# A change to a kernel

A Trainium2 kernel in Tile for eight cores. Each change is traced through the code before it is run; then its result is given, and at the end why.

## The inputs

From the reference program:

~~~python
D_MODEL = 1024
BATCH = 1
SEQ = 1024
DEPTH = 1
CHUNK = 64
N_MEM = 256
MEM_HEADS = 4
MEM_HEAD_DIM = D_MODEL // MEM_HEADS
MIX_WIDTH = D_MODEL
HG_WIDTH = MIX_WIDTH // 2
HG_HEADS = 4
HG_HEAD_DIM = HG_WIDTH // HG_HEADS
SB_WIDTH = MIX_WIDTH - HG_WIDTH
SB_HEADS = 8
SB_HEAD_DIM = SB_WIDTH // SB_HEADS
SB_BLOCK = 128
D_FF = 2816
IN_COLS = 4 * HG_WIDTH + 3 * SB_WIDTH
EPS = 1e-6
kernel_name = "hybrid_hgrn2_stickbreaking_macaron_layer"
_drawn_inputs = setup_float32
def setup_float32(seed: int = 0) -> dict:
    key = jax.random.key(0)
    ks = jax.random.split(key, 24)
    f32 = jnp.float32
    def w(k, shape, fan_in, gain=1.0):
        return (jax.random.normal(k, shape, f32) * (gain * fan_in ** -0.5)).astype(f32)
    def norm_gain(k, shape):
        return (1.0 + 0.02 * jax.random.normal(k, shape, f32)).astype(f32)
    return {
        "x": jax.random.normal(ks[0], (BATCH, SEQ, D_MODEL), f32),
        "mem": jax.random.normal(ks[1], (BATCH, N_MEM, D_MODEL), f32),
        "ffn1_norm": norm_gain(ks[2], (DEPTH, D_MODEL)),
        "ffn1_w_gu": w(ks[3], (DEPTH, D_MODEL, 2 * D_FF), D_MODEL),
        "ffn1_w_down": w(ks[4], (DEPTH, D_FF, D_MODEL), D_FF),
        "mix_norm": norm_gain(ks[5], (DEPTH, D_MODEL)),
        "w_in": w(ks[6], (DEPTH, D_MODEL, IN_COLS), D_MODEL),
        "hg_lb_raw": (0.5 * jax.random.normal(ks[7], (DEPTH + 1, HG_WIDTH), f32)).astype(f32),
        "hg_gnorm": norm_gain(ks[8], (DEPTH, HG_WIDTH)),
        "sb_gnorm": norm_gain(ks[9], (DEPTH, SB_WIDTH)),
        "w_out": w(ks[10], (DEPTH, MIX_WIDTH, D_MODEL), MIX_WIDTH),
        "mem_q_norm": norm_gain(ks[11], (DEPTH, D_MODEL)),
        "mem_kv_norm": norm_gain(ks[12], (DEPTH, D_MODEL)),
        "mem_w_q": w(ks[13], (DEPTH, D_MODEL, D_MODEL), D_MODEL),
        "mem_w_kv": w(ks[14], (DEPTH, D_MODEL, 2 * D_MODEL), D_MODEL),
        "mem_w_o": w(ks[15], (DEPTH, D_MODEL, D_MODEL), D_MODEL),
        "ffn2_norm": norm_gain(ks[16], (DEPTH, D_MODEL)),
        "ffn2_w_gu": w(ks[17], (DEPTH, D_MODEL, 2 * D_FF), D_MODEL),
        "ffn2_w_down": w(ks[18], (DEPTH, D_FF, D_MODEL), D_FF),
        "final_norm": norm_gain(ks[19], (D_MODEL,)),
    }
def setup_float32(seed=0):
    import zlib
    import numpy as np
    out = dict(_drawn_inputs(seed))
    spreads = {}
    factors = {'ffn1_norm': 5.357,
     'mix_norm': 2.816,
     'hg_gnorm': 8.0,
     'sb_gnorm': 14.311,
     'mem_q_norm': 8.0,
     'mem_kv_norm': 8.0,
     'ffn2_norm': 8.0,
     'final_norm': 8.052}
    for name, (base, spread) in spreads.items():
        noise = np.random.default_rng([zlib.crc32(name.encode()), seed]).standard_normal(out[name].shape)
        drawn = base * np.exp(spread * noise) if base else spread * noise
        out[name] = __import__('jax').numpy.asarray(drawn.astype(out[name].dtype))
    for name, factor in factors.items():
        out[name] = (out[name] * factor).astype(out[name].dtype)
    return out
def setup_inputs():
    return {k: jnp.asarray(v).astype(jnp.bfloat16) for k, v in setup_float32(0).items()}
~~~

## The kernel

This version passes the check below.

~~~python
from concourse import mybir
import concourse.bass as bass
from concourse.masks import make_identity
BF = mybir.dt.bfloat16
F32 = mybir.dt.float32
H = mybir.dt.float16
A = mybir.ActivationFunctionType
ALU = mybir.AluOpType
AX = mybir.AxisListType
ET = mybir.EngineType
ALL = [list(range(8))]
EPS = 1e-6
RC = 63488
R2 = RC + 15872
R3 = R2 + 49152
E0 = 33792
IN_FLIGHT = 4
def input_shard_spec():
    return {"hg_lb_raw": (None, ("core_a", "core_b"))}
def kernel(tc, ins, outs):
    nc = tc.nc
    with (
        tc.sbuf_pool(name="P", bufs=1) as P,
        tc.sbuf_pool(name="R", bufs=1) as R,
        tc.psum_pool(name="PSA", bufs=2) as PSA,
        tc.psum_pool(name="PSM", bufs=4) as PSM,
        tc.psum_pool(name="PST", bufs=2) as PST,
        tc.manual_schedule(engines={ET.Pool, ET.SP, ET.Activation, ET.DVE, ET.PE}),
    ):
        body(tc, nc, ins, outs[0], P, R, PSA, PSM, PST)
def body(tc, nc, ins, out, P, R, PSA, PSM, PST):
    V, S, G, T = nc.vector, nc.scalar, nc.gpsimd, nc.tensor
    pid = nc.sync.partition_id()
    flight = []
    def rt(shape, dt, off, name):
        return R.tile(shape, dt, name=name, offset=off)
    def mm():
        return PSM.tile([128, 512], F32, name="mm")
    def acc():
        return PSA.tile([128, 512], F32, name="acc")
    def trp(dt=H):
        return PST.tile([128, 8, 128], dt, name="tr")
    def after(a, b):
        tc.add_manual_dep(a.ins, b.ins.name,
                          mybir.DependencyInfo(mybir.DependencyClass.Sync, mybir.DependencyReason.DATA),
                          reason="bounded queue")
    def load(o, i):
        ins_ = nc.sync.dma_start(out=o, in_=i)
        if len(flight) >= IN_FLIGHT + 4:
            after(ins_, flight[-IN_FLIGHT])
        flight.append(ins_)
        return ins_
    def copy(eng, o, i):
        if eng is S:
            S.activation(o, i, A.Copy)
        else:
            eng.tensor_copy(o, i)
    def bc(ap, n):
        return ap.unsqueeze(2).to_broadcast([ap.shape[0], ap.shape[1], n])
    def mid_bc(ap, n, m):
        return ap.unsqueeze(1).to_broadcast([ap.shape[0], n, m])
    def bcast(cc, dst, src, sem, kind="rearrange", pattern="R p S f -> S p R f"):
        cc.remote_dma_broadcast_einops(dst[0:src.shape[0]], src[:], remote_sem=sem, **{kind: pattern})
    r1 = rt([128, 8, 256], H, RC, "r1")
    r2 = rt([128, 8, 96], H, RC + 4096, "r2")
    qT = rt([128, 8, 128], H, RC + 5632, "qT")
    kT = rt([128, 8, 128], H, RC + 7680, "kT")
    vr = rt([128, 8, 64], H, RC + 9728, "vr")
    fr = rt([128, 8, 128], H, RC + 10752, "fr")
    qr = rt([128, 8, 128], H, RC + 12800, "qr")
    ir = rt([128, 8, 64], H, RC + 14848, "ir")
    kva = P.tile([128, 8, 512], H, name="kva")
    osr = P.tile([128, 8, 64], H, name="osr")
    ohr = P.tile([128, 8, 64], H, name="ohr")
    x3 = ins["x"][0].rearrange("(t p) c -> t p c", p=128)
    xall = rt([128, 8, 1024], BF, 0, "xall")
    xs = [xall[:, t, :] for t in range(8)]
    gpid = nc.gpsimd.partition_id()
    wg1 = rt([128, 8, 704], BF, 32768, "wg1")
    wg1h = wg1[:].bitcast(H)
    wgv = ins["ffn1_w_gu"][0].rearrange("(k p) (two c) -> p k two c", p=128, two=2)
    vrow = rt([46, 128], BF, 55808, "vrow")
    S.dma_start(out=xs[0], in_=x3[0])
    S.dma_start(out=vrow[0:8, :], in_=ins["ffn1_norm"][0].rearrange("(k p) -> k p", p=128))
    S.preload_act_table_set("silu_and_others")
    for kh in range(2):
        ks = slice(4 * kh, 4 * kh + 4)
        for two in range(2):
            load(wg1[:, ks, 256 * two:256 * two + 256], wgv[:, ks, two, bass.ds(pid * 256, 256)])
    for t in range(1, 8):
        load(xs[t], x3[t])
    for two in range(2):
        load(wg1[:, :, 512 + 96 * two:608 + 96 * two], wgv[:, :, two, bass.ds(pid * 96 + 2048, 96)])
    zer = P.tile([128, 128], BF, name="zer")
    V.memset(zer[:], 0.0)
    warm = P.tile([128, 512], BF, name="hT")
    V.memset(warm[:], 0.0)
    def keep_warm(n, rhs):
        ps = mm()
        for _ in range(n):
            T.matmul(ps[:], zer[:], rhs, start=True, stop=True)
    keep_warm(5, warm[:])
    ident = P.tile([128, 128], BF, name="ident")
    make_identity(nc, ident[:])
    ident_h = P.tile([128, 128], H, name="ident_h")
    V.tensor_copy(ident_h[:], ident[:])
    ident2 = P.tile([128, 128], BF, name="ident2")
    V.tensor_scalar(ident2[:], ident[:], 2.0, None, op0=ALU.mult)
    onesf = P.tile([128, 128], F32, name="onesf")
    V.memset(onesf[:], 1.0)
    ones_b = P.tile([1, 128], BF, name="ones_b")
    V.memset(ones_b[:], 1.0)
    epst = P.tile([128, 1], F32, name="epst")
    V.memset(epst[:], EPS)
    mhalf = P.tile([128, 8], F32, name="mhalf")
    V.memset(mhalf[:], -0.5)
    def pow_rstd(dst):
        V.tensor_scalar(dst, dst, 1.0 / 1024, EPS, op0=ALU.mult, op1=ALU.add)
        G.tensor_tensor(dst, dst, mhalf[:, 0:dst.shape[1]], op=ALU.pow)
    for t_ in (qT, kT):
        G.memset(t_[64:128, :, :], 0.0)
    for i, n in enumerate(("mix_norm", "mem_q_norm", "mem_kv_norm", "ffn2_norm")):
        G.dma_start(out=vrow[8 * i + 8:8 * i + 16, :], in_=ins[n][0].rearrange("(k p) -> k p", p=128))
    G.dma_start(out=vrow[40:44, :], in_=ins["sb_gnorm"][0].rearrange("(k p) -> k p", p=128))
    G.dma_start(out=vrow[44:46, :], in_=ins["hg_lb_raw"][:, :])
    grow = rt([1, 512], BF, 56576, "grow")
    G.dma_start(out=grow[:], in_=ins["hg_gnorm"][0:1, :])
    vps = trp(BF)
    T.transpose(vps[:, 0, 0:8], vrow[0:8, :], ident[0:8, 0:8])
    vt0 = P.tile([128, 8], F32, name="vt0")
    V.tensor_copy(vt0[:], vps[:, 0, 0:8])
    cc1 = tc.collective(replica_groups=ALL,
                        shared_outs=[t[:] for t in (r1, r2, kva, fr, vr, qr, ir, ohr, osr)] + [qT[0:64], kT[0:64]], sems=9)
    with cc1 as cc:
        s_r1, s_r2, s_kv, s_f, s_sb, s_q, s_iv, s_oh, s_os = cc.sems
        ss1 = P.tile([128, 8], F32, name="ss1")
        sqj = P.tile([128, 1024], BF, name="sqj")
        a1 = rt([128, 8, 256], H, 44032, "a1")
        a2 = rt([128, 8, 96], H, 48128, "a2")
        sil = P.tile([128, 512], H, name="sil")
        xT = []
        def prep(t):
            S.activation(sqj[:], xs[t], A.Square, accum_out=ss1[:, t:t + 1])
            xt = rt([128, 8, 128], BF, 16384 + 2048 * t, f"xT{t}")
            ps = trp(BF)
            for k in range(8):
                T.transpose(ps[:, k, :], xs[t][:, k * 128:(k + 1) * 128], ident[:])
            copy(V, xt[:], ps[:])
            xT.append(xt)
            if t:
                pow_rstd(ss1[:, t:t + 1])
        def gate_mm(t, c0, w, between=None):
            ps = mm()
            for k in range(8):
                if k == 4 and between is not None:
                    between()
                T.matmul(ps[:, 0:2 * w], xT[t][:, k, :], wg1h[:, k, c0:c0 + 2 * w], start=(k == 0), stop=(k == 7))
            so = (t % 2) * 256
            S.activation(sil[:, so:so + w], ps[:, 0:w], A.Silu, scale=ss1[:, t:t + 1])
            return ps
        def gate_mul(t, ps, a, w):
            so = (t % 2) * 256
            V.scalar_tensor_tensor(a[:, t, :], ps[:, w:2 * w], ss1[:, t:t + 1], sil[:, so:so + w],
                                   op0=ALU.mult, op1=ALU.mult)
        prep(0)
        keep_warm(2, warm[:])
        for k in range(8):
            V.tensor_scalar(wg1h[:, k, 0:512], wg1[:, k, 0:512], vt0[:, k:k + 1], None, op0=ALU.mult)
        pow_rstd(ss1[:, 0:1])
        mem = rt([128, 2, 1024], BF, 49664, "mem")
        memh = mem[:].bitcast(H)
        mT = [P.tile([128, 8, 128], H, name="xr0"), P.tile([128, 8, 128], H, name="mT1")]
        wd1 = []
        wdv = ins["ffn1_w_down"][0].rearrange("(n two p) c -> n p two c", p=128, two=2)
        for n in range(11):
            w = rt([128, 2, 1024], BF, R2 + 4096 * n, f"wd1_{n}")
            for two in range(2):
                load(w[:, two, :], wdv[n][:, two, :])
            wd1.append(w)
            if n == 1:
                memv = ins["mem"][0].rearrange("(t p) c -> p t c", p=128)
                for t in range(2):
                    load(mem[:, t, :], memv[:, t, :])
        winv = ins["w_in"][0].rearrange("(k p) c -> p k c", p=128)
        wg_in = {}
        for i, (n, c0) in enumerate((("f", 512), ("sq", 2048), ("sk", 2560), ("q", 0), ("i", 1024), ("sv", 3072), ("g", 1536))):
            w = rt([128, 8, 512], BF, R3 + 8192 * i, f"win_{n}")
            for half in range(4):
                ks = slice(2 * half, 2 * half + 2)
                load(w[:, ks, :], winv[:, ks, c0:c0 + 512])
            wg_in[n] = w
        ssm = P.tile([128, 2], F32, name="ssm")
        def mem_T(t):
            ps = trp()
            for k in range(8):
                T.transpose(ps[:, k, :], memh[:, t, k * 128:(k + 1) * 128], ident_h[:])
            V.tensor_tensor(mT[t][:], ps[:], bc(vt[:, 24:32], 128), op=ALU.mult)
        for t in range(8):
            ps = gate_mm(t, 0, 256)
            if t == 0:
                prep(1)
            if t + 2 < 8:
                prep(t + 2)
            gate_mul(t, ps, a1, 256)
            if t == 2:
                trii = P.tile([128, 128], H, name="trii")
                G.memset(trii[:], -8.0)
                G.affine_select(out=trii[:], in_=trii[:], compare_op=ALU.is_ge, fill=0.0, base=0,
                                pattern=[[-1, 128]], channel_multiplier=1)
                mstr = P.tile([128, 128], H, name="mstr")
                G.memset(mstr[:], -8.0)
                G.affine_select(out=mstr[:], in_=mstr[:], compare_op=ALU.is_gt, fill=0.0, base=0,
                                pattern=[[1, 128]], channel_multiplier=-1)
                mincl = P.tile([128, 128], H, name="mincl")
                G.memset(mincl[:], 1.0)
                G.affine_select(out=mincl[:], in_=mincl[:], compare_op=ALU.is_ge, fill=0.0, base=0,
                                pattern=[[1, 128]], channel_multiplier=-1)
                mneg = P.tile([128, 128], BF, name="mneg")
                G.memset(mneg[:], 0.0)
                G.affine_select(out=mneg[:], in_=mneg[:], compare_op=ALU.is_gt, fill=-1e6, base=0,
                                pattern=[[1, 128]], channel_multiplier=-1)
                vps = trp(BF)
                T.transpose(vps[:, 0, 0:46], vrow[:, :], ident[0:46, 0:46])
                vt = P.tile([128, 46], F32, name="vt")
                V.tensor_copy(vt[:], vps[:, 0, 0:46])
            if t == 3:
                for k in range(8):
                    V.tensor_scalar(wg1h[:, k, 512:704], wg1[:, k, 512:704], vt0[:, k:k + 1], None, op0=ALU.mult)
        for m in range(2):
            S.activation(sqj[:], mem[:, m, :], A.Square, accum_out=ssm[:, m:m + 1])
        pow_rstd(ssm[:])
        bcast(cc, r1, a1, s_r1)
        xown = rt([128, 1024], BF, 53760, "xown")
        G.tensor_copy(xown[:], xall[:, bass.ds(gpid, 1), :].rearrange("p o c -> p (o c)"))
        for t in range(8):
            gate_mul(t, gate_mm(t, 512, 96), a2, 96)
            if t == 2:
                for m in range(2):
                    V.tensor_scalar(memh[:, m, :], mem[:, m, :], ssm[:, m:m + 1], None, op0=ALU.mult)
            if t in (4, 6):
                mem_T((t - 4) // 2)
        bcast(cc, r2, a2, s_r2)
        aT = rt([128, 22, 128], H, 57856, "aT")
        r1f = r1[:].rearrange("p r f -> p (r f)")
        r2f = r2[:].rearrange("p r f -> p (r f)")
        def transposes(dst, src, c0, n, eng):
            ps = trp()
            for c in range(n):
                T.transpose(ps[:, c, :], src[:, c * 128:(c + 1) * 128], ident_h[:])
            copy(eng, dst[:, c0:c0 + n, :], ps[:, 0:n, :])
        y0, y1 = acc(), acc()
        def add_in(y, h, eye, x):
            T.matmul(y[:], eye[:], x[:, h * 512:(h + 1) * 512], start=True, stop=False)
        def down(y, h, lo, hi):
            for c in range(lo, hi):
                T.matmul(y[:], aT[:, c, :], wd1[c // 2][:, c % 2, h * 512:(h + 1) * 512],
                         start=False, stop=(c == 21))
        cc.wait_inc(s_r1, 16, acquire=[r1[:]])
        transposes(aT, r1f[:, 0:1024], 0, 8, V)
        transposes(aT, r1f[:, 1024:2048], 8, 8, S)
        S.preload_act_table_set("natural_log_exp_and_others")
        lbw = P.tile([128, 8], F32, name="lbw")
        V.tensor_tensor(lbw[:, 0:1], vt[:, 44:45], vt[:, 45:46], op=ALU.subtract)
        V.tensor_scalar(lbw[:, 1:2], lbw[:, 0:1], 40.0, -40.0, op0=ALU.min, op1=ALU.max)
        S.activation(lbw[:, 2:3], lbw[:, 1:2], A.Exp)
        S.activation(lbw[:, 3:4], lbw[:, 2:3], A.Ln, bias=1.0)
        V.tensor_tensor(lbw[:, 4:5], lbw[:, 1:2], lbw[:, 3:4], op=ALU.subtract)
        S.activation(lbw[:, 5:6], lbw[:, 4:5], A.Exp)
        add_in(y0, 0, ident2, xown)
        down(y0, 0, 0, 16)
        cc.wait_inc(s_r2, 16, acquire=[r2[:]])
        transposes(aT, r2f[:, :], 16, 6, V)
        add_in(y1, 1, ident2, xown)
        down(y1, 1, 0, 16)
        down(y0, 0, 16, 22)
        ssr = P.tile([128, 16], F32, name="ssr")
        def residual(h, y, scale, xin, xout, col):
            sl = slice(h * 512, (h + 1) * 512)
            V.scalar_tensor_tensor(xout[:, sl], y[:], scale, xin[:, sl], op0=ALU.mult, op1=ALU.add)
            S.activation(sqj[:, sl], xout[:, sl], A.Square, accum_out=ssr[:, col + h:col + h + 1])
        def rstd_of(dst, col, pool):
            V.tensor_tensor(dst, ssr[:, col:col + 1], ssr[:, col + 1:col + 2], op=ALU.add)
            if pool:
                pow_rstd(dst)
            else:
                S.activation(dst, dst, A.Ln, scale=1.0 / 1024, bias=epst[:])
                S.activation(dst, dst, A.Exp, scale=-0.5)
        def new_hT():
            return P.tile([128, 8, 128], H, name="hT")
        def residual_T(ys, mid, end, first0, first1, scale, xout, col, g0, hT):
            def turn(h):
                ps = trp()
                for c in range(4):
                    T.transpose(ps[:, c, :], xout[:, (4 * h + c) * 128:(4 * h + c + 1) * 128], ident_h[:])
                V.tensor_tensor(hT[:, 4 * h:4 * h + 4, :], ps[:, 0:4, :],
                                bc(vt[:, g0 + 4 * h:g0 + 4 * h + 4], 128), op=ALU.mult)
            V.tensor_scalar(xout[:, 0:512], ys[0][:], scale, None, op0=ALU.mult)
            mid()
            turn(0)
            end()
            S.activation(xout[:, 512:1024], ys[1][:], A.Copy, scale=scale)
            first0()
            turn(1)
            first1()
            for h in range(2):
                sl = slice(h * 512, (h + 1) * 512)
                S.activation(sqj[:, sl], xout[:, sl], A.Square, accum_out=ssr[:, col + h:col + h + 1])
        def col_proj0(w, c0, hT, cs=range(4), ps=None):
            if ps is None:
                ps = mm()
            psv = ps[:].rearrange("p (h t) -> p h t", h=4)
            for c in cs:
                for k in range(4):
                    T.matmul(psv[:, c, :], w[:, k, c0 + c * 128:c0 + (c + 1) * 128], hT[:, k, :],
                             start=(c == 0 and k == 0), stop=False, skip_group_check=True)
            return psv
        def col_proj1(w, c0, hT, psv, cs=range(4)):
            for c in cs:
                for k in range(4, 8):
                    T.matmul(psv[:, c, :], w[:, k, c0 + c * 128:c0 + (c + 1) * 128], hT[:, k, :],
                             start=False, stop=(k == 7), skip_group_check=True)
            return psv
        def col_proj(w, c0, hT):
            return col_proj1(w, c0, hT, col_proj0(w, c0, hT))
        x1 = P.tile([128, 1024], H, name="xr1")
        h2T = new_hT()
        pf_, psq_ = mm(), mm()
        residual_T((y0, y1), lambda: down(y1, 1, 16, 19), lambda: down(y1, 1, 19, 22),
                   lambda: col_proj0(wg_in["f"], 0, h2T, range(0, 2), pf_),
                   lambda: col_proj0(wg_in["f"], 0, h2T, range(2, 4), pf_), 0.5, x1, 0, 8, h2T)
        pf = pf_[:].rearrange("p (h t) -> p h t", h=4)
        psq = col_proj0(wg_in["sq"], 0, h2T, range(4), psq_)
        rs2 = P.tile([128, 1], F32, name="rs2")
        rstd_of(rs2[:], 0, True)
        dg = rt([128, 128], F32, 56064, "dg")
        V.tensor_scalar(dg[:], ident[:], rs2[:], None, op0=ALU.mult)
        rbf = P.tile([128, 128], F32, name="rbf")
        sqs = rt([64, 8, 128], H, 34816, "sqs")
        sks = rt([64, 8, 128], H, 36864, "sks")
        vs = rt([128, 8, 64], H, 38912, "vs")
        fs = rt([128, 8, 128], H, 39936, "fs")
        qs = rt([128, 8, 128], H, 41984, "qs")
        is_ = rt([128, 8, 64], H, 44032, "is")
        col_proj1(wg_in["f"], 0, h2T, pf, range(2))
        rbp = mm()
        T.matmul(rbp[:, 0:128], onesf[:], dg[:], start=True, stop=True)
        S.activation(rbf[:], rbp[:, 0:128], A.Copy)
        col_proj1(wg_in["f"], 0, h2T, pf, range(2, 4))
        def proj_hg(psv, dst):
            for d in range(2):
                V.tensor_tensor(dst[:].rearrange("p (h d) t -> p h d t", d=2)[:, :, d, :], psv,
                                mid_bc(rbf[:], 4, 128), op=ALU.mult)
        def proj_sb(psv, dst, hhs=(0, 1)):
            d4 = dst[:].rearrange("d (c h) t -> d c h t", h=2)
            for hh in hhs:
                p0 = slice(64 * hh, 64 * hh + 64)
                V.tensor_tensor(d4[:, :, hh, :], psv[p0], mid_bc(rbf[p0], 4, 128), op=ALU.mult)
        def proj_mm(ps, n, ks):
            for k in ks:
                T.matmul(ps[:], h2T[:, k, :], wg_in[n][:, k, :], start=(k == 0), stop=(k == 7))
        ghg = rt([128, 512], BF, 58880, "ghg")
        psg = mm()
        T.matmul(psg[:], ones_b[:], grow[:], start=True, stop=True)
        S.activation(ghg[:], psg[:], A.Copy)
        proj_hg(pf, fs)
        bcast(cc, fr, fs, s_f)
        proj_sb(col_proj1(wg_in["sq"], 0, h2T, psq), sqs)
        bcast(cc, qT, sqs, s_sb)
        psk = col_proj(wg_in["sk"], 0, h2T)
        proj_sb(psk, sks, (0,))
        cc.wait_inc(s_f, 16, acquire=[fr[:]])
        frf = fr[:].rearrange("p r t -> p (r t)")
        V.tensor_scalar(frf, frf, -1.0, 44.0, op0=ALU.mult, op1=ALU.min)
        proj_sb(psk, sks, (1,))
        bcast(cc, kT, sks, s_sb)
        e = rt([128, 1024], F32, 18432, "e")
        L1 = rt([128, 1024], F32, 22528, "L1")
        L2 = rt([128, 1024], F32, 26624, "L2")
        B = rt([128, 1024], F32, 30720, "B")
        qrf = qr[:].rearrange("p r t -> p (r t)")
        S.activation(e[:], frf, A.Exp)
        S.activation(L1[:], e[:], A.Ln, bias=1.0)
        S.activation(L2[:], e[:], A.Ln, scale=lbw[:, 5:6], bias=1.0)
        S.preload_act_table_set("softplus")
        proj_hg(col_proj(wg_in["q"], 0, h2T), qs)
        bcast(cc, qr, qs, s_q)
        Lk = rt([128, 1024], F32, 53248, "Lk")
        V.scalar_tensor_tensor(Lk[:], frf, lbw[:, 3:4], L1[:], op0=ALU.subtract, op1=ALU.subtract)
        psi = mm()
        proj_mm(psi, "i", range(8))
        V.tensor_scalar(is_[:].rearrange("p s f -> p (s f)"), psi[:], rs2[:], None, op0=ALU.mult)
        bcast(cc, ir, is_, s_iv)
        wkv = rt([128, 8, 2, 128], BF, RC, "wkv")
        wkvv = ins["mem_w_kv"][0].rearrange("(k p) (two c) -> p k two c", p=128, two=2)
        wout = rt([128, 8, 1024], BF, R2, "wout")
        wmq = rt([128, 8, 1024], BF, R2 + 16384, "wmq")
        wmo = rt([128, 8, 1024], BF, R2 + 32768, "wmo")
        for w, n in ((wout, "w_out"), (wmq, "mem_w_q"), (wmo, "mem_w_o")):
            wvw = ins[n][0].rearrange("(k p) c -> p k c", p=128)
            for q in range(8):
                load(w[:, q, :], wvw[:, q, :])
            if n == "w_out":
                for two in range(2):
                    load(wkv[:, :, two, :], wkvv[:, :, two, bass.ds(pid * 128, 128)])
        wg2 = []
        wg2v = ins["ffn2_w_gu"][0].rearrange("(k p) (two b c) -> p k two b c", p=128, two=2, b=8)
        def load_wg2(b):
            w = rt([128, 2, 8, 352], BF, R3 + 11264 * b if b < 5 else 11264 * (b - 5), f"wg2_{b}")
            for two in range(2):
                for kh in range(2):
                    load(w[:, two, 4 * kh:4 * kh + 4, :], wg2v[:, 4 * kh:4 * kh + 4, two, b, :])
            wg2.append(w)
        first = len(flight) - 2
        for b in range(5):
            load_wg2(b)
        psv_ = PST.tile([128, 512], F32, name="tr")
        proj_mm(psv_, "sv", range(5))
        cc.wait_inc(s_sb, 32, acquire=[qT[0:64], kT[0:64]])
        qTf = qT[:].rearrange("p r t -> p (r t)")
        V.tensor_tensor_scan(B[:], L2[:], L1[:], 0.0, op0=ALU.add, op1=ALU.subtract)
        Bs = B[:].rearrange("p (n t) -> p n t", t=32)
        B4 = B[:].rearrange("p (c i t) -> p c i t", c=8, i=4)
        mids = B4[:, :, :, 15]
        D = rt([128, 1024], F32, 26624, "D")
        Eq = rt([128, 1024], BF, 45056, "Eq")
        Kb = rt([128, 8, 4, 32], BF, 47104, "Kb")
        Qm = rt([128, 1024], BF, 49152, "Qm")
        Qi = rt([128, 8, 4, 32], BF, 51200, "Qi")
        V.tensor_tensor(D[:].rearrange("p (n t) -> p n t", t=32), Bs, Bs[:, :, 15:16].to_broadcast([128, 32, 32]),
                        op=ALU.subtract)
        ww = P.tile([128, 8, 4, 4], F32, name="ww")
        wwh = P.tile([128, 8, 4, 4], BF, name="wwh")
        fsc = P.tile([128, 7, 4], F32, name="fsc")
        fsh = P.tile([128, 7, 4], BF, name="fsh")
        dcy = P.tile([128, 8], F32, name="dcy")
        G.tensor_tensor(ww[:], mids.unsqueeze(3).to_broadcast([128, 8, 4, 4]),
                        mids.unsqueeze(2).to_broadcast([128, 8, 4, 4]), op=ALU.subtract)
        G.tensor_scalar(ww[:], ww[:], 0.0, None, op0=ALU.min)
        G.tensor_tensor(fsc[:], B4[:, 1:8, :, 15], B4[:, 0:7, 3, 15:16].to_broadcast([128, 7, 4]), op=ALU.subtract)
        V.memset(dcy[:, 0:1], 0.0)
        G.tensor_tensor(Lk[:], Lk[:], D[:], op=ALU.subtract)
        off = [0]
        for j in range(8):
            off.append(off[-1] + (8 - j) * 128)
        off.append(off[-1])
        sp = rt([128, 4608], H, 0, "sp")
        sw = rt([128, 4608], H, 9216, "sw")
        pieces = []
        for j in reversed(range(8)):
            c = 0
            n = (8 - j) * 128
            while c < n:
                w = min(512, n - c)
                pieces.append((j, c, w))
                c += w
        def logits(ps, j, c, w):
            T.matmul(ps[:, 0:w], kT[:, j, :], qTf[:, j * 128 + c:j * 128 + c + w], start=True, stop=(c > 0),
                     skip_group_check=True)
            if c == 0:
                T.matmul(ps[:, 0:128], ident[:], mneg[:], start=False, stop=True, skip_group_check=True)
        held = {}
        for n, (j, c, w) in enumerate(pieces):
            ps = acc() if n in (10, 11) else mm()
            o = off[j] + c
            logits(ps, j, c, w)
            if n == 3:
                proj_mm(psv_, "sv", range(5, 8))
            if n >= 6:
                held[(j, c)] = ps
            S.activation(sp[:, o:o + w], ps[:, 0:w], A.Softplus, scale=0.125)
            lo = max(c, 128)
            if lo < c + w:
                V.tensor_tensor(sp[:, off[j] + lo:o + w], sp[:, off[j] + lo:o + w],
                                sp[:, off[j + 1] + lo - 128:off[j + 1] + c + w - 128], op=ALU.add)
        S.preload_act_table_set("natural_log_exp_and_others")
        V.tensor_scalar(vs[:].rearrange("p s f -> p (s f)"), psv_[:], rs2[:], None, op0=ALU.mult)
        bcast(cc, vr, vs, s_iv)
        S.activation(wwh[:], ww[:], A.Exp)
        S.activation(fsh[:], fsc[:], A.Exp)
        S.activation(dcy[:, 1:8], fsc[:, :, 3], A.Exp)
        S.activation(Kb[:].rearrange("p c i t -> p (c i t)"), Lk[:], A.Exp)
        gx = rt([128, 512], H, 57856, "gx")
        psg = PST.tile([128, 512], F32, name="tr")
        for k in range(8):
            T.matmul(psg[:], h2T[:, k, :], wg_in["g"][:, k, :], start=(k == 0), stop=(k == 7))
        V.tensor_scalar(gx[:], psg[:], rs2[:], None, op0=ALU.mult)
        ge = rt([128, 512], F32, 59904, "ge")
        gs = rt([128, 512], H, 61952, "gs")
        Qm4 = Qm[:].rearrange("p (c i t) -> p c i t", c=8, i=4)
        dcb = rt([128, 64, 8], F32, 20480, "dcb")
        G.tensor_copy(dcb[:], mid_bc(dcy[:], 64, 8))
        Kw = [Kb[:].rearrange("p c i t -> p (c i t)"), None, None, None]
        for i, ko, eng in ((3, 53248, V), (1, 34816, G), (2, 36864, G)):
            n = 256 * (i + 1)
            kw = rt([128, n + 128 - 32 * (i + 1)], BF, ko, f"ki{i}")
            if i < 3:
                G.memset(kw[:, n:], 0.0)
            Kw[i] = kw[:]
            ki = kw[:, 0:n].rearrange("p (c i t) -> p c i t", c=8, t=32)
            eng.tensor_tensor(ki, Kb[:, :, 0:i + 1, :],
                              wwh[:, :, i, 0:i + 1].unsqueeze(3).to_broadcast([128, 8, i + 1, 32]), op=ALU.mult)
        V.tensor_scalar(ge[:], gx[:], -1.0, 44.0, op0=ALU.mult, op1=ALU.min)
        KdN = rt([128, 8, 128], BF, 18432, "KdN")
        Sal = rt([128, 64, 8], BF, 22528, "Sal")
        At = rt([128, 8, 128], H, 23552, "At")
        oss = rt([128, 8, 64], H, 30720, "oss")
        ohs = rt([128, 8, 64], H, 31744, "ohs")
        def hg_state():
            ps = trp(BF)
            for c in range(8):
                T.transpose(ps[:, c, :], Kw[3][:, c * 128:(c + 1) * 128], ident[:])
            cc.wait_inc(s_q, 16, acquire=[qr[:]])
            V.tensor_copy(KdN[:], ps[:])
            V.tensor_tensor(Qm[:], qrf, Eq[:], op=ALU.mult)
            G.tensor_tensor(Qi[:, 1:8, :, :].rearrange("p c i t -> p (c i) t"),
                            Qm4[:, 1:8, :, :].rearrange("p c i t -> p (c i) t"),
                            bc(fsh[:].rearrange("p c i -> p (c i)"), 32), op=ALU.mult)
        def hg_kv():
            cc.wait_inc(s_iv, 32, acquire=[ir[:], vr[:]])
            kvp = mm()
            kvp3 = kvp[:].rearrange("p (v c) -> p v c", c=8)
            for c in range(8):
                T.matmul(kvp3[:, :, c], KdN[:, c, :], ir[:, c, :], start=True, stop=True, skip_group_check=True)
            V.tensor_tensor_scan(Sal[:].rearrange("p v c -> p (v c)"), dcb[:].rearrange("p v c -> p (v c)"),
                                 kvp[:], 0.0, op0=ALU.mult, op1=ALU.add)
        def hg_att(g):
            ps = mm()
            psv = ps[:].rearrange("p (c t) -> p c t", c=4)
            for cc_ in range(4):
                c = 4 * g + cc_
                for i in range(4):
                    k0 = 128 * c if i == 0 else 32 * (i + 1) * c
                    T.matmul(psv[:, cc_, 32 * i:32 * i + 32], Kw[i][:, k0:k0 + 128], Qm4[:, c, i, :],
                             start=(cc_ == 0 and i == 0), stop=(cc_ == 3 and i == 3), skip_group_check=True)
            V.tensor_tensor(At[:, 4 * g:4 * g + 4, :], psv, mid_bc(mincl[:], 4, 128), op=ALU.mult)
        def hg_out():
            op_ = mm()
            opv = op_[:].rearrange("p (c v) -> p c v", c=8)
            for c in range(8):
                T.matmul(opv[:, c, :], At[:, c, :], ir[:, c, :], start=True, stop=(c == 0))
                if c:
                    T.matmul(opv[:, c, :], Qi[:, c, :, :].rearrange("p i t -> p (i t)"), Sal[:, :, c - 1],
                             start=False, stop=True)
            V.tensor_copy(ohs[:].rearrange("p c v -> p (c v)"), op_[:])
            bcast(cc, ohr, ohs, s_oh)
        def sb_weights(j, c, w):
            ps = held.get((j, c))
            o = off[j] + c
            if ps is None:
                ps = mm()
                logits(ps, j, c, w)
            lo = max(c, 128)
            if lo < c + w:
                T.matmul(ps[:, lo - c:w], mstr[:], sp[:, off[j + 1] + lo - 128:off[j + 1] + c + w - 128],
                         start=False, stop=False, skip_group_check=True)
            T.matmul(ps[:, 0:w], trii[:], sp[:, o:o + w], start=False, stop=True, skip_group_check=True)
            S.activation(sw[:, o:o + w], ps[:, 0:w], A.Exp, scale=0.125)
        ops = []
        def sb_values(half, js):
            if len(ops) == half:
                ops.append(acc())
            for j in js:
                for i in range(max(j, 4 * half), 4 * half + 4):
                    o = off[j] + (i - j) * 128
                    T.matmul(ops[half][:, (i - 4 * half) * 64:(i - 4 * half + 1) * 64], sw[:, o:o + 128], vr[:, j, :],
                             start=(j == 0 and i == 4 * half), stop=(j == i), skip_group_check=True)
        hss = P.tile([128, 8], F32, name="hss")
        def sb_norm():
            for half in range(2):
                S.activation(sqj[:, 512 + 256 * half:768 + 256 * half], ops[half][:, 0:256], A.Square)
                V.tensor_reduce(hss[:, 4 * half:4 * half + 4],
                                sqj[:, 512 + 256 * half:768 + 256 * half].rearrange("p (i d) -> p i d", i=4),
                                AX.X, ALU.add)
            S.activation(hss[:], hss[:], A.Ln, scale=1.0 / 64, bias=epst[:])
            S.activation(hss[:], hss[:], A.Exp, scale=-0.5)
            for half in range(2):
                b = slice(4 * half, 4 * half + 4)
                sent = V.tensor_tensor(oss[:, b, :], ops[half][:, 0:256].rearrange("p (i d) -> p i d", i=4),
                                       bc(hss[:, b], 64), op=ALU.mult)
            return sent
        def gate(n):
            if n == 0:
                S.activation(ge[:], ge[:], A.Exp)
            elif n == 1:
                S.activation(ge[:], ge[:], A.Ln, bias=1.0)
            else:
                S.activation(gs[:], ge[:], A.Exp, scale=-1.0)
                V.tensor_tensor(gx[:], gx[:], ghg[:], op=ALU.mult)
                V.tensor_tensor(gx[:], gx[:], gs[:], op=ALU.mult)
        for n in range(6, 12):
            sb_weights(*pieces[n])
            if n == 8:
                S.activation(Eq[:], D[:], A.Exp)
        for _ in range(3):
            T.matmul(psv_[:], zer[:], wout[:, 0, 0:512], start=True, stop=True)
        hg_state()
        sb_weights(*pieces[4])
        sb_weights(*pieces[5])
        hg_kv()
        sb_weights(*pieces[3])
        gate(0)
        hg_att(0)
        sb_weights(*pieces[2])
        hg_att(1)
        gate(1)
        sb_weights(*pieces[1])
        sb_weights(*pieces[0])
        gate(2)
        sb_values(0, range(4))
        sb_values(1, range(4))
        hg_out()
        sb_values(1, range(4, 8))
        sent = sb_norm()
        after(flight[first], sent)
        bcast(cc, osr, oss, s_os)
        kvs = rt([128, 512], H, 48128, "kvs")
        def mem_kv(n, which):
            ps = mm()
            for k in range(8):
                l, r_ = (wkv[:, k, 0, :], mT[n][:, k, :]) if which == 0 else (mT[n][:, k, :], wkv[:, k, 1, :])
                T.matmul(ps[:, 0:128], l, r_, start=(k == 0), stop=(k == 7))
            o = 256 * which + 128 * n
            copy(S, kvs[:, o:o + 128], ps[:, 0:128])
        mem_kv(0, 0)
        mem_kv(0, 1)
        mem_kv(1, 0)
        mem_kv(1, 1)
        bcast(cc, kva, kvs, s_kv, "repeat", "R p f -> S p R f")
        sqh = rt([128, 512], BF, E0 + 0, "sqh")
        on = rt([128, 512], H, E0 + 2048, "on")
        oT = rt([128, 8, 128], H, E0 + 4096, "oT")
        hst = P.tile([128, 4], F32, name="hst")
        oh = ohr[:].rearrange("p r v -> p (r v)")
        of = osr[:].rearrange("p r v -> p (r v)")
        y0, y1 = acc(), acc()
        def w_out(y, h, lo, hi):
            for c in range(lo, hi):
                T.matmul(y[:], oT[:, c, :], wout[:, c, h * 512:(h + 1) * 512], start=False, stop=(c == 3))
        keep_warm(4, wout[:, 0, 0:512])
        add_in(y0, 0, ident_h, x1)
        add_in(y1, 1, ident_h, x1)
        cc.wait_inc(s_oh, 16, acquire=[ohr[:]])
        V.tensor_tensor(sqh[:], oh, oh, op=ALU.mult)
        V.tensor_reduce(hst[:], sqh[:].rearrange("p (h d) -> p h d", h=4), AX.X, ALU.add)
        S.activation(hst[:], hst[:], A.Ln, scale=1.0 / 128, bias=epst[:])
        S.activation(hst[:], hst[:], A.Exp, scale=-0.5)
        V.tensor_tensor(gx[:], oh, gx[:], op=ALU.mult)
        V.tensor_tensor(on[:].rearrange("p (h d) -> p h d", h=4), gx[:].rearrange("p (h d) -> p h d", h=4),
                        bc(hst[:], 128), op=ALU.mult)
        cc.wait_inc(s_os, 16, acquire=[osr[:]])
        ps = trp()
        for c in range(4):
            T.transpose(ps[:, c, :], of[:, c * 128:(c + 1) * 128], ident_h[:])
        for c in range(4):
            S.activation(oT[:, 4 + c, :], ps[:, c, :], A.Copy, scale=vt[:, 40 + c:41 + c])
        w_out(y0, 0, 4, 6)
        psh = trp()
        for c in range(4):
            T.transpose(psh[:, c, :], on[:, c * 128:(c + 1) * 128], ident_h[:])
        copy(V, oT[:, 0:4, :], psh[:, 0:4, :])
        w_out(y0, 0, 6, 8)
        w_out(y0, 0, 0, 4)
        cc.wait_inc(s_kv, 16, acquire=[kva[:]])
    frow = rt([1, 1024], BF, E0 + 25600, "frow")
    load(frow[:], ins["final_norm"][:].unsqueeze(0))
    for b in range(5, 8):
        load_wg2(b)
    wd2 = []
    wdv2 = ins["ffn2_w_down"][0].rearrange("(n two p) c -> n p two c", p=128, two=2)
    x2 = P.tile([128, 1024], H, name="xr0")
    h3T = new_hT()
    pq_, pq2_ = mm(), mm()
    residual_T((y0, y1), lambda: w_out(y1, 1, 4, 7), lambda: (w_out(y1, 1, 7, 8), w_out(y1, 1, 0, 4)),
               lambda: col_proj0(wmq, 0, h3T, range(0, 2), pq_),
               lambda: col_proj0(wmq, 0, h3T, range(2, 4), pq_), 1.0, x2, 2, 16, h3T)
    pq0 = pq_[:].rearrange("p (h t) -> p h t", h=4)
    psv = col_proj0(wmq, 512, h3T, range(4), pq2_)
    col_proj1(wmq, 0, h3T, pq0)
    col_proj1(wmq, 512, h3T, psv)
    rs3 = P.tile([128, 1], F32, name="rs3")
    rstd_of(rs3[:], 2, False)
    V.tensor_scalar(rs3[:], rs3[:], 0.0625, None, op0=ALU.mult)
    q2T = rt([128, 8, 128], H, E0 + 6144, "q2T")
    pr = rt([128, 4, 256], H, E0 + 8192, "pr")
    pT = rt([128, 8, 128], H, E0 + 10240, "pT")
    o2T = rt([128, 8, 128], H, E0 + 12288, "o2T")
    dgh = P.tile([128, 4, 128], H, name="sil")
    sc = []
    mst = [P.tile([128, 4], F32, name=f"mst{h}") for h in range(4)]
    def scores(h):
        ps = mm()
        for dc in range(2):
            T.matmul(ps[:, 0:256], q2T[:, 2 * h + dc, :], kva[:, 2 * h + dc, 0:256], start=(dc == 0), stop=(dc == 1))
        sc.append(ps[:, 0:256])
    def probs(h):
        m = mst[h]
        V.tensor_reduce(m[:, 0:1], sc[h], AX.X, ALU.max)
        V.tensor_scalar(m[:, 1:2], m[:, 0:1], rs3[:], -1.0, op0=ALU.mult, op1=ALU.mult)
        S.activation(pr[:, h, :], sc[h], A.Exp, scale=rs3[:], bias=m[:, 1:2], accum_out=m[:, 2:3])
    def probs_T(h):
        m = mst[h]
        V.reciprocal(m[:, 3:4], m[:, 2:3])
        V.tensor_scalar(dgh[:, h, :], ident_h[:], m[:, 3:4], None, op0=ALU.mult)
        ps = PST.tile([128, 2, 128], F32, name="tr")
        for n in range(2):
            T.matmul(ps[:, n, :], pr[:, h, n * 128:(n + 1) * 128], dgh[:, h, :], start=True, stop=True)
        return ps
    def values(h):
        ps = mm()
        psv = ps[:, 0:256].rearrange("p (r t) -> p r t", r=2)
        for dc in range(2):
            for n in range(2):
                T.matmul(psv[:, dc, :], kva[:, 2 * h + dc, 256 + n * 128:384 + n * 128], pT[:, 2 * h + n, :],
                         start=(n == 0), stop=(n == 1))
        copy(S, o2T[:, 2 * h:2 * h + 2, :], psv)
    def mem_out(h, half):
        for c in (2 * h, 2 * h + 1):
            T.matmul((y0, y1)[half][:], o2T[:, c, :], wmo[:, c, half * 512:(half + 1) * 512],
                     start=False, stop=(c == 7))
    y0, y1 = acc(), acc()
    copy(V, q2T[:, 0:4, :], pq0)
    copy(S, q2T[:, 4:8, :], psv)
    scores(0)
    probs(0)
    scores(1)
    probs(1)
    for h, y in ((0, y0), (1, y1)):
        add_in(y, h, ident_h, x2)
    scores(2)
    scores(3)
    def probs_pT(h):
        ps = probs_T(h)
        if h < 2:
            probs(h + 2)
        copy(V, pT[:, 2 * h:2 * h + 2, :], ps[:])
    keep_warm(2, wmo[:, 0, 0:512])
    probs_pT(0)
    probs_pT(1)
    values(0)
    probs_pT(2)
    values(1)
    mem_out(0, 0)
    probs_pT(3)
    values(2)
    mem_out(1, 0)
    values(3)
    mem_out(2, 0)
    mem_out(3, 0)
    gfin = rt([128, 1024], BF, E0 + 27648, "gfin")
    for n in range(11):
        wd2.append(rt([128, 2, 1024], BF, R2 + 4096 * n, f"wd2_{n}"))
    for half in range(2):
        hs = slice(512 * half, 512 * half + 512)
        for n in range(11):
            load(wd2[n][:, :, hs], wdv2[n][:, :, hs])
    x3_ = P.tile([128, 1024], H, name="xr1")
    h4T = new_hT()
    def gu2(p_, two, b, ks):
        for k in ks:
            T.matmul(p_[:, 0:352], h4T[:, k, :], wg2[b][:, two, k, :], start=(k == 0), stop=(k == 7))
    pg, pu = mm(), mm()
    residual_T((y0, y1), lambda: (mem_out(0, 1), mem_out(1, 1)), lambda: (mem_out(2, 1), mem_out(3, 1)), lambda: gu2(pg, 0, 0, range(4)),
               lambda: gu2(pu, 1, 0, range(4)), 1.0, x3_, 4, 32, h4T)
    S.preload_act_table_set("silu_and_others")
    rs4 = P.tile([128, 1], F32, name="rs4")
    rstd_of(rs4[:], 4, True)
    af = rt([128, 2816], H, E0 + 14336, "af")
    sil = P.tile([128, 512], H, name="sil")
    aT2 = rt([128, 22, 128], H, E0 + 19968, "aT2")
    done = 0
    for b in range(8):
        if b:
            pg, pu = mm(), mm()
        gu2(pg, 0, b, range(0 if b else 4, 8))
        gu2(pu, 1, b, range(0 if b else 4, 8))
        if b == 5:
            for h in range(2):
                ps = acc()
                T.matmul(ps[:], ones_b[:], frow[:, h * 512:(h + 1) * 512], start=True, stop=True)
                S.activation(gfin[:, h * 512:(h + 1) * 512], ps[:], A.Copy)
        ready = 352 * b // 128
        if ready > done:
            transposes(aT2, af[:, done * 128:ready * 128], done, ready - done, V)
            done = ready
        sl = sil[:, 0:352]
        S.activation(sl, pg[:, 0:352], A.Silu, scale=rs4[:])
        V.scalar_tensor_tensor(af[:, b * 352:(b + 1) * 352], pu[:, 0:352], rs4[:], sl,
                               op0=ALU.mult, op1=ALU.mult)
    x4 = rt([128, 1024], F32, E0 + 0, "x4")
    u = rt([128, 1024], H, E0 + 4096, "u")
    yall = rt([128, 8, 1024], H, R3, "yall")
    yn = rt([128, 8, 1024], BF, R3 + 16384, "yn")
    rs5 = P.tile([128, 1], F32, name="rs5")
    rs5a = P.tile([128, 8, 1], F32, name="rs5a")
    pieces = ((0, 256), (256, 512), (512, 768), (768, 896), (896, 1024))
    with tc.collective(replica_groups=ALL, shared_outs=[yall[:], rs5a[:]], sems=2) as cc:
        s_y, s_rs = cc.sems
        ys = [acc() if n < 2 else mm() for n in range(len(pieces))]
        def down2(n, c0, c1):
            lo, hi = pieces[n]
            for c in range(c0, c1):
                T.matmul(ys[n][:, 0:hi - lo], aT2[:, c, :], wd2[c // 2][:, c % 2, lo:hi],
                         start=(c == 0), stop=(c == 21))
        down2(0, 0, 6)
        transposes(aT2, af[:, 19 * 128:22 * 128], 19, 3, V)
        for n, (lo, hi) in enumerate(pieces):
            y = ys[n]
            down2(n, 6 if n == 0 else 0, 22)
            V.scalar_tensor_tensor(x4[:, lo:hi], y[:, 0:hi - lo], 0.5, x3_[:, lo:hi], op0=ALU.mult, op1=ALU.add)
            S.activation(sqj[:, lo:hi], x4[:, lo:hi], A.Square, accum_out=ssr[:, 6 + n:7 + n])
            V.tensor_tensor(u[:, lo:hi], x4[:, lo:hi], gfin[:, lo:hi], op=ALU.mult)
            if 0 < n < 4:
                V.tensor_tensor(ssr[:, 6:7], ssr[:, 6:7], ssr[:, 6 + n:7 + n], op=ALU.add)
            cc.remote_dma_broadcast_einops(yall[:, :, lo:hi], u[:, lo:hi], remote_sem=s_y,
                                           repeat="R p f -> S p R f")
        V.tensor_tensor(rs5[:], ssr[:, 6:7], ssr[:, 10:11], op=ALU.add)
        pow_rstd(rs5[:])
        bcast(cc, rs5a, rs5, s_rs, "repeat", "R p f -> S p R f")
        cc.wait_inc(s_y, 80, acquire=[yall[:]])
        cc.wait_inc(s_rs, 16, acquire=[rs5a[:]])
    ov = out[0].rearrange("(r p) c -> p r c", p=128)
    for r in range(8):
        V.tensor_scalar(yn[:, r, :], yall[:, r, :], rs5a[:, r, :], None, op0=ALU.mult)
        nc.sync.dma_start(out=ov[:, r, :], in_=yn[:, r, :])
~~~

## The check

Each version is built for the chip and then run in the instruction-level simulator with its race detector on. The run must end, and the outputs must be finite and agree with the reference within bounds. A version can fail by a data race, a semaphore race, a deadlock, NaN or inf, wrong values, a read of memory that it has not written, or a refusal by the build. The simulator fills memory that was never written with NaN and refuses most reads of bytes that still belong to an earlier tile. Tile gives a tile its slot at its first write; tiles of one tag take their slots in the order in which the code first writes them, while other ready work may be reordered; a deadlock over slots is found when the kernel is built. The race detector takes semaphore waits and drains, with what follows from them, as order. Queue order serves between TensorE's matmuls and transposes, except in the row-tile case below; on another engine it does not order a compute instruction's write after an earlier compute instruction's read, whatever the distance. It also counts as data races, when nothing orders them, two engines on one PSUM bank and 32-partition quadrant, reads included; two matmuls from different row tiles of one tiling mode into one bank and quadrant; and two Pool instructions in which different Q7 cores both read or both write the same 16 partitions, the cores being counted from each operand's start partition. A wait on an engine's compute instruction covers its earlier compute instructions. Most reads of SBUF or PSUM bytes last written under another tensor's name are refused, padding included.

## Change 1, to the kernel above

~~~diff
--- before.py
+++ after.py
@@ -1,5 +1,6 @@
 from concourse import mybir
 import concourse.bass as bass
+from concourse.libnrt import CoreAddress, get_dma_mask_from_physical, logical_to_physical_core_id
 from concourse.masks import make_identity
 BF = mybir.dt.bfloat16
 F32 = mybir.dt.float32
@@ -410,7 +411,7 @@
                 for kh in range(2):
                     load(w[:, two, 4 * kh:4 * kh + 4, :], wg2v[:, 4 * kh:4 * kh + 4, two, b, :])
             wg2.append(w)
-        first = len(flight) - 2
+        first = len(flight) - 1
         for b in range(5):
             load_wg2(b)
         psv_ = PST.tile([128, 512], F32, name="tr")
@@ -787,14 +788,15 @@
         V.scalar_tensor_tensor(af[:, b * 352:(b + 1) * 352], pu[:, 0:352], rs4[:], sl,
                                op0=ALU.mult, op1=ALU.mult)
     x4 = rt([128, 1024], F32, E0 + 0, "x4")
-    u = rt([128, 1024], H, E0 + 4096, "u")
-    yall = rt([128, 8, 1024], H, R3, "yall")
-    yn = rt([128, 8, 1024], BF, R3 + 16384, "yn")
-    rs5 = P.tile([128, 1], F32, name="rs5")
-    rs5a = P.tile([128, 8, 1], F32, name="rs5a")
-    pieces = ((0, 256), (256, 512), (512, 768), (768, 896), (896, 1024))
-    with tc.collective(replica_groups=ALL, shared_outs=[yall[:], rs5a[:]], sems=2) as cc:
-        s_y, s_rs = cc.sems
+    u = rt([128, 1026], H, E0 + 4096, "u")
+    us = u[:, 1024:1026].bitcast(F32)
+    yall = rt([128, 8, 1026], H, R3, "yall")
+    yn = rt([128, 8, 1024], BF, R3 + 16512, "yn")
+    rs5 = P.tile([128, 8], F32, name="rs5")
+    pieces = ((0, 512), (512, 768), (768, 896), (896, 1024))
+    G.memset(yall[:], 0.0)
+    with tc.collective(replica_groups=ALL, shared_outs=[yall[:]], sems=1) as cc:
+        (s_y,) = cc.sems
         ys = [acc() if n < 2 else mm() for n in range(len(pieces))]
         def down2(n, c0, c1):
             lo, hi = pieces[n]
@@ -809,16 +811,23 @@
             V.scalar_tensor_tensor(x4[:, lo:hi], y[:, 0:hi - lo], 0.5, x3_[:, lo:hi], op0=ALU.mult, op1=ALU.add)
             S.activation(sqj[:, lo:hi], x4[:, lo:hi], A.Square, accum_out=ssr[:, 6 + n:7 + n])
             V.tensor_tensor(u[:, lo:hi], x4[:, lo:hi], gfin[:, lo:hi], op=ALU.mult)
-            if 0 < n < 4:
-                V.tensor_tensor(ssr[:, 6:7], ssr[:, 6:7], ssr[:, 6 + n:7 + n], op=ALU.add)
-            cc.remote_dma_broadcast_einops(yall[:, :, lo:hi], u[:, lo:hi], remote_sem=s_y,
-                                           repeat="R p f -> S p R f")
-        V.tensor_tensor(rs5[:], ssr[:, 6:7], ssr[:, 10:11], op=ALU.add)
-        pow_rstd(rs5[:])
-        bcast(cc, rs5a, rs5, s_rs, "repeat", "R p f -> S p R f")
-        cc.wait_inc(s_y, 80, acquire=[yall[:]])
-        cc.wait_inc(s_rs, 16, acquire=[rs5a[:]])
+            if n:
+                last = n == len(pieces) - 1
+                V.tensor_tensor(us if last else ssr[:, 6:7], ssr[:, 6:7], ssr[:, 6 + n:7 + n], op=ALU.add)
+        for arm in tc.SwitchCoreId([ET.Pool]):
+            node, rank = arm.node_id_4, arm.logical % 8
+            chip = [logical_to_physical_core_id(arm.logical - rank + r, node) for r in range(8)]
+            to = CoreAddress.from_physical(chip[0])
+            for lo, hi in pieces:
+                hi += 2 * (hi == 1024)
+                cc.remote_dma(yall[:, rank, lo:hi], u[:, lo:hi], remote_sem=s_y, pid=to.pnc, routing_id=to.rid,
+                              dma_engine_mask=get_dma_mask_from_physical(chip[rank], chip[0]))
+            if rank == 0:
+                engines = sum(get_dma_mask_from_physical(c, chip[0]).bit_count() for c in chip)
+                cc.wait_inc(s_y, len(pieces) * engines, acquire=[yall[:]])
+    V.tensor_scalar(rs5[:].unsqueeze(2), yall[:, :, 1024:1026].bitcast(F32), 1.0 / 1024, EPS, op0=ALU.mult, op1=ALU.add)
+    G.tensor_tensor(rs5[:], rs5[:], mhalf[:], op=ALU.pow)
     ov = out[0].rearrange("(r p) c -> p r c", p=128)
     for r in range(8):
-        V.tensor_scalar(yn[:, r, :], yall[:, r, :], rs5a[:, r, :], None, op0=ALU.mult)
+        V.tensor_scalar(yn[:, r, :], yall[:, r, 0:1024], rs5[:, r:r + 1], None, op0=ALU.mult)
         nc.sync.dma_start(out=ov[:, r, :], in_=yn[:, r, :])
~~~

### Trace

1. The diff, in order.
 - The import adds `CoreAddress`, `get_dma_mask_from_physical` and `logical_to_physical_core_id`.
 - `first` moves from `len(flight) - 2` to `len(flight) - 1`, so one load later carries the wait on `sent`.
 - `u` grows to 1026 halves, with `us` an F32 view of its last two. `yall` grows to `[128, 8, 1026]`, `yn` moves to `R3 + 16512`, `rs5` becomes `[128, 8]`, and `rs5a` goes.
 - `pieces` goes from five to four. `G.memset(yall[:], 0.0)` is added. The collective has one shared tensor and one semaphore.
 - In the loop the broadcasts go, and the last sum goes to `us`.
 - A Pool `SwitchCoreId` sends four `remote_dma` per core to core 0, and only rank 0 waits.
 - The rstd is computed on all eight columns after the gather, and the output loop reads `rs5[:, r:r + 1]`.

2. The `first` hunk. Before it, `flight` ends with the eight `wmo` loads, so index len-2 is `wmo` row q=6 and len-1 is q=7. `after(flight[first], sent)` makes that load wait for the V write of `oss`. Could `sent` need a load behind it? `sb_norm` reads `ops`, fed by `sw` and `vr`. The weights used up to there, `wg_in` and `wout` among them, are loaded before q=7. The wg2 loads stay behind the same SP wait. The load of q=6 now runs earlier, into `R2 + 32768 + 12288`, once wd1_11 bytes (44KiB upward); wd1_n is 4096 each with 11 tiles, ending at 45056, and q=6 starts at 45056, so it meets no wd1 tile. No cycle.

3. Bytes of `u`. It starts at E0+4096 and ends at E0+6148, four bytes into `q2T` (E0+6144). Is `q2T` alive? Its last reader is `scores(3)`, long before the `us` write, and Tile orders that write after it. Nothing reads `q2T` later. `us` is at 33792+6144 = 39936, a multiple of 4. SBUF write by V in F32 is legal.

4. Bytes of `yall`. R3 = 63488+15872+49152 = 128512. The size is 8·1026·2 = 16416, so it ends at R3+16416; `yn` begins at R3+16512 and ends at R3+32896. Both lie on wg2_0 to wg2_2, read by `gu2` for b = 0, 1, 2. The memset waits through Tile on the PE reads of wg2_0 and wg2_1; `yn` waits for wg2_1 and wg2_2. wd2 ends at R2+45056, below R3. The P pool still takes 32 bytes for `rs5` and loses `rs5a`, so it does not grow.

5. Pieces by hand. n=0: columns 0 to 512, `ys[0]` an acc bank, 512 fp32 = one 2 KiB bank, legal. n=1: 512 to 768, acc. n=2: 768 to 896, mm. n=3: 896 to 1024, mm. `ssr` columns 6, 7, 8, 9 receive the squares. n=1: 6 += 7. n=2: 6 += 8. n=3: `us` = 6 + 9. The sum covers all four. `down2(0, 0, 6)` and then 6 to 22 gives chunks 0 to 21 with one start and one stop. Chunks 19 to 21 are transposed before they are read, since `done` ends at 352·7//128 = 19.

6. Sends. The loop in each arm covers lo:hi, with the last one 896:1026, so every column of `u`, `us` included, is written under its own name before being sent. The destination `yall[:, rank, lo:hi]` matches in shape. Pool waits for V through Tile's semaphores on `u`. Source and destination are both H, so there is no cast.

7. Count at rank 0. The passing code waits 80 for five broadcasts, i.e. 16 per piece over eight senders, or two increments per sender and piece. The new wait is `len(pieces) * engines`, with engines summed from the same mask function used in the sends. If each mask has two bits, engines = 16 and the wait is 64; with other masks, sends and sum still agree. The wait takes the full total of one semaphore, so a partial set cannot meet it. On other ranks nothing increments and nothing waits.

8. Could a peer's write land before core 0's memset? The memset is in program order before `tc.collective(... shared_outs=[yall[:]])`, and the passing kernel reuses wg2 bytes for `yall` through the same entry, so the ready signal has to follow local accesses of `yall`, the memset being one. Peers send inside that collective. The handshake code is not printed; the printed order supports it.

9. Pool neighbours. Memset and later Pool work start at partition 0, so each Q7 core keeps its own 16 partitions. The Trainium skill warns of a Pool instruction that reads partitions a different core wrote in the preceding one, which is not the case here.

10. The reads after. `yall[:, :, 1024:1026].bitcast(F32)` has row step 2052 bytes = 513 words, offset 2048, aligned; its shape `[128, 8, 1]` matches `rs5[:].unsqueeze(2)`. On rank 0 the acquire precedes it. On others the bytes are memset zeros: 1e-6 to the -0.5 is 1000, and 0 times 1000 is 0, finite. V to Pool to V on `rs5` goes through Tile's semaphores, and `mhalf[:]` is `[128, 8]`.

11. Are zeros on ranks 1 to 7 wrong values? Their `out` is all zero. The lines shown do not say whose output is compared. The explicit memset and the rank-0 gather fit a layout where core 0's output counts; if every core were compared, this would be wrong on every run.

12. F32 sums carried as two halves. The low half may have an fp16 NaN pattern in some of the 1024 rows. The only H access to these bytes after `us` is the DMA, which copies bytes; arithmetic reads them as F32, and the output loop stops at 1024. Whether a finiteness test looks at the DMA's H view is not printed.

13. Weighing. Nothing in bytes, banks, counts or order fails on the printed lines. The riskiest new access is the peers' write into core 0's memset `yall`, closed by the memset standing before the collective that shares it. What remains is the zero output on the other cores, as wrong values, and the half-pair view of the sums. The forecast is a pass, with wrong values as the leading alternative.

Verdict before the run: it passes the check (chance of passing: 66 in 100).

### Result

The version produced NaN or inf.

~~~text
concourse.bass_interp.WorkerFailure: Worker process crashed during simulation: 1 (exit code 1), 5 (exit code 1), 6 (exit code 1), 8 (exit code 1)
Worker 1 raised bass_rust.NonfiniteError: u_1845 has 2 nan elements, 0.01201923076923077%
(The other workers' errors are in this exception's `raised`, and on stderr.)
~~~

## Trying a fix

Step 12 found this. In `u_1845`, 2 NaN elements at 0.01201923% imply 16640 elements, 128 rows by 130 columns: the last send, `u[:, 896:1026]`. Its H view splits the F32 sum in `us`. An F32 view on both sides keeps the bytes and sum whole.

~~~diff
--- before.py
+++ after.py
@@ -821,5 +821,6 @@
             for lo, hi in pieces:
                 hi += 2 * (hi == 1024)
-                cc.remote_dma(yall[:, rank, lo:hi], u[:, lo:hi], remote_sem=s_y, pid=to.pnc, routing_id=to.rid,
+                cc.remote_dma(yall[:, rank, lo:hi].bitcast(F32), u[:, lo:hi].bitcast(F32),
+                              remote_sem=s_y, pid=to.pnc, routing_id=to.rid,
                               dma_engine_mask=get_dma_mask_from_physical(chip[rank], chip[0]))
             if rank == 0:
~~~

All piece bounds and row pitches are even, so each view is aligned. An F32 NaN or inf needs eight exponent ones, which a pair of finite halves cannot supply, and the sum is a finite F32. Bytes, sends and counts stay the same. The remaining risks are the zero output on ranks 1 to 7, the completion count and the memset's order against peers, none of which the first run reached. Chance of passing: 84 in 100.

The patched version passed the check.

The pass bears out the dtype of the last send's view as the fault. The patched version was not run on a chip. The patch only quiets the check: the same bytes go to the same addresses, with the same sends and counts. It gives up nothing. The forecast's "none of which the first run reached" is too wide, since the memset and three sends precede the failing send in program order.

## Why change 1 failed

The deciding rule follows from the element count in the message together with the passing run: the source of the send is tested for finiteness in the dtype of its access pattern. The low half of an F32 mantissa is close to arbitrary bits, and read as fp16 its exponent field is all ones about once in 32. Before the change, `u` held only fp16 products, and the rstd went in its own send from the F32 tile `rs5`.

On a chip (not run) only the checker objects: the Trainium skill's DMA page gives memcpy as the default operation and a cast only where the dtypes differ, so the bytes would arrive unchanged and be read again as F32.

The trace in hindsight. Step 12 had the mechanism: "The low half may have an fp16 NaN pattern in some of the 1024 rows." It then let the matter go with "Whether a finiteness test looks at the DMA's H view is not printed." The check lists NaN or inf as a failure without confining it to arithmetic results, and the send's own operand is `u[:, lo:hi]`, an `H` view. A rate of one in 32 over 1024 rows gives about 32 expected bad patterns, which makes the failure near certain rather than a residue. Step 6 noted "Source and destination are both H, so there is no cast" and took that as reassurance, although it is the dtype that the test applies.

Step 11's other doubt, zeros on ranks other than 0, also stands in the patched version: it keeps `G.memset(yall[:], 0.0)`, sends only to `chip[0]`, and passes. So it is no fault under this check.

Two smaller slips had no part in the failure. Step 7 says "On other ranks nothing increments and nothing waits", but a read of `yall` after the arms join waits on every rank for the largest count that any arm announced, and the join pads the other ranks' count up to it. Step 2 speaks of "wd1_11 bytes", but the loop `for n in range(11)` ends at `wd1_10`; its conclusion that the load meets no wd1 tile holds.

To carry over. When a change packs F32 bits into an fp16 tile to share one DMA, check the dtype of the access pattern that the DMA names: this simulator tests it for NaN even though the copy moves bytes, and low mantissa halves hit the fp16 NaN or inf patterns about once in 32.
